# A change to a kernel

A Trainium2 kernel in raw Bass for eight cores. Each change is traced through the code before it is run; then its result is given, and at the end why.

## The inputs

From the reference program:

~~~python
D_MODEL = 1024
BATCH = 8
SEQ = 2048
DEPTH = 2
MIX_WIDTH = D_MODEL // 2
RET_HEADS = 4
RET_V_DIM = MIX_WIDTH // RET_HEADS
RET_QK_DIM = RET_V_DIM // 2
RET_CHUNK = 128
SC_WIDTH = MIX_WIDTH
SC_KERNEL = 3
CF_WIDTH = MIX_WIDTH
CF_KERNEL = 31
N_BRANCH = 3
D_FF = int(round(8 * D_MODEL / 3 / 256)) * 256
FFN_KERNEL = 3
ROPE_BASE = 10000.0
EPS = 1e-6
IN_SIZES = [RET_HEADS * RET_QK_DIM, RET_HEADS * RET_QK_DIM, MIX_WIDTH, MIX_WIDTH,
            SC_WIDTH, SC_WIDTH, SC_WIDTH, CF_WIDTH, CF_WIDTH, N_BRANCH * D_MODEL]
IN_WIDTH = sum(IN_SIZES)
def setup_inputs(seed: int = 0) -> dict:
    key = jax.random.key(seed)
    ks = jax.random.split(key, 20)
    f32 = jnp.float32
    def w(k, shape, fan_in):
        return jax.random.normal(k, shape, f32) * (fan_in ** -0.5)
    def gain(k, shape):
        return 1.0 + 0.02 * jax.random.normal(k, shape, f32)
    def small(k, shape):
        return 0.01 * jax.random.normal(k, shape, f32)
    L = DEPTH
    return {
        "x": jax.random.normal(ks[0], (BATCH, SEQ, D_MODEL), f32),
        "norm_mix_pre": gain(ks[1], (L, D_MODEL)),
        "norm_mix_post": gain(ks[2], (L, D_MODEL)),
        "norm_ffn_pre": gain(ks[3], (L, D_MODEL)),
        "norm_ffn_post": gain(ks[4], (L, D_MODEL)),
        "w_in": w(ks[5], (L, D_MODEL, IN_WIDTH), D_MODEL),
        "w_ret_out": w(ks[6], (L, MIX_WIDTH, D_MODEL), MIX_WIDTH),
        "sc_conv_w": w(ks[7], (L, SC_KERNEL, SC_WIDTH), SC_KERNEL),
        "w_sc_out": w(ks[8], (L, SC_WIDTH, D_MODEL), SC_WIDTH),
        "cf_conv_w": w(ks[9], (L, CF_KERNEL, CF_WIDTH), CF_KERNEL),
        "cf_conv_b": small(ks[10], (L, CF_WIDTH)),
        "cf_ln_g": gain(ks[11], (L, CF_WIDTH)),
        "cf_ln_b": small(ks[12], (L, CF_WIDTH)),
        "w_cf_out": w(ks[13], (L, CF_WIDTH, D_MODEL), CF_WIDTH),
        "w_o": w(ks[14], (L, D_MODEL, D_MODEL), D_MODEL),
        "w_up": w(ks[15], (L, D_MODEL, 2 * D_FF), D_MODEL),
        "ffn_conv_w": w(ks[16], (L, FFN_KERNEL, 2 * D_FF), FFN_KERNEL),
        "w_down": w(ks[17], (L, D_FF, D_MODEL), D_FF),
    }
~~~

## The kernel

This version passes the check below. Parts that the changes do not touch are left out, as marked.

~~~python
import numpy as np
import concourse.bass as bass
import concourse.mybir as mybir
from concourse.bass_utils import run_bass_kernel_spmd
F32 = mybir.dt.float32
BF16 = mybir.dt.bfloat16
AF = mybir.ActivationFunctionType
ALU = mybir.AluOpType
D = 1024
SEQ = 2048
NL = 2
NFF = 22
# ... lines 13 to 18 stand in the diff
NCST = 1186
def _blk(w):
    K, n = w.shape
# ... lines 22 to 32 left out
    for name, kc, n in blocks:
# ... lines 34 to 67 left out
    for name, kc, n in blocks:
# ... lines 69 to 71 left out
def prep_pv(inp, l):
    pv = np.zeros((128, NPV), np.float32)
# ... lines 74 to 113 left out
class Sem:
    def __init__(self, nc, name):
        self.name = name
        self.h = nc.alloc_semaphore(name=name)
        self.n = 0
        self.at = {}
    def inc(self, key, by=1):
        self.n += by
        self.at[key] = self.n
        return by
    def note(self, key):
        self.at[key] = self.n
    def count(self, key):
        return self.at.get(key, 0)
class Sketch:
    def wait_ge(self, *a):
        return self
    def then_inc(self, *a):
        return self
# ... lines 133 to 140 left out
    def wait_ge(self, sem, key):
        v = sem.count(key)
        if self.past.get(sem.name, 0) < v:
            self.past[sem.name] = v
            self.e.wait_ge(sem.h, v)
class Banks:
    def __init__(self, first):
        self.first = first
        self.at = {}
# ... lines 150 to 154 left out
    def take(self, key, sem, freed_key, n=1, at=None):
        if at is None:
            if n == 2:
                self.g += self.g % 2
            at = self.g % self.size
            self.g += n
        free = self.freed[at:at + n]
        self.freed[at:at + n] = [(sem, freed_key)] * n
        self.at[key] = at
        return at, (free[0] if n == 1 else free)
def build():
# ... lines 166 to 169 left out
    pv_d = nc.dram_tensor("pv", [128, NL, NPV], F32, kind="ExternalInput").ap()
# ... lines 171 to 174 left out
    X = nc.alloc_sbuf_tensor("X", [128, 8, D], F32)
    HT = nc.alloc_sbuf_tensor("HT", [128, 8, 1024], BF16)
    RING = nc.alloc_sbuf_tensor("RING", [128, RING_B // 2], BF16)
    CST = nc.alloc_sbuf_tensor("CST", [128, NCST], F32)
    PV = nc.alloc_sbuf_tensor("PVt", [128, NL, NPV], F32)
    GPOST = nc.alloc_sbuf_tensor("GPOST", [128, D], F32)
    GPRE = nc.alloc_sbuf_tensor("GPRE", [128, D], F32)
# ... lines 182 to 188 stand in the diff
    HC = nc.alloc_sbuf_tensor("HC", [128, 2, NFF, 2], F32)
    HCT = nc.alloc_sbuf_tensor("HCT", [128, 2, NFF], F32)
    SM = nc.alloc_sbuf_tensor("SMALL", [128, 64], F32)
    NRM = nc.alloc_sbuf_tensor("NRM", [128, 4, 8], F32)
    HALF = nc.alloc_sbuf_tensor("HALF", [128, 4], F32)
    PS = nc.alloc_psum_tensor("PS", [128, 8, 512], F32)
    ARENA = nc.alloc_sbuf_tensor("arena", [128, 105 * 512], BF16)
    def place(kb, shape, dtype):
        n = int(np.prod(shape))
        o = int(kb * 512)
        a = ARENA[:, o:o + n * (2 if dtype == F32 else 1)]
        if dtype == F32:
            a = a.bitcast(F32)
        if len(shape) == 1:
            return a
        if len(shape) == 2:
            return a.rearrange("p (a b) -> p a b", a=shape[0])
        return a.rearrange("p (a b c) -> p a b c", a=shape[0], b=shape[1])
# ... lines 207 to 213 stand in the diff
    ON, AA = [place(60 + 2 * i, [512], F32) for i in range(2)], [place(64 + i, [512], BF16) for i in range(2)]
    PJ, BJ = [place(66 + 3 * i, [1026], BF16) for i in range(2)], [place(72 + 2 * i, [1024], BF16) for i in range(2)]
    DGS = [place(76 + i, [3, 128], BF16) for i in range(2)]
    G, CB = place(78, [4, 1056], BF16), [place(24 + 2 * j, [1024], BF16) for j in range(4)]
# ... lines 218 to 224 left out
    WD, ACTT = place(0, [NFF, 1024], BF16), place(44, [NFF, 1024], BF16)
    ACC = [[place(88 + 8 * i + 4 * gv, [1024], F32) for gv in range(2)] for i in range(2)]
    PN = {"f": [place(76 + 4 * i, [1024], F32) for i in range(2)], "m": [place(88 + 4 * i, [1024], F32) for i in range(2)]}
    HN = {"f": [place(84 + 2 * i, [1024], BF16) for i in range(2)], "m": [place(96 + 2 * i, [1024], BF16) for i in range(2)]}
    SQ = {"f": [place(72 + 2 * i, [1024], BF16) for i in range(2)], "m": [place(100 + 2 * i, [1024], BF16) for i in range(2)]}
# ... lines 230 to 232 left out
    NS = 4
    stream = [(s, name) for s in range(NS) for name, _, _ in blocks if not name.startswith("wd")]
    block_no = {b: i for i, b in enumerate(stream)}
    lies, over = [], []
# ... lines 237 to 242 left out
        over.append(max([j for j in range(i) if lies[j][0] < top + size and lies[j][1] > top], default=-1))
# ... lines 244 to 249 left out
    with nc.cleanup_on_exit():
        id_in, cst_in, pv_in, wd_in = Sem(nc, "id_in"), Sem(nc, "cst_in"), Sem(nc, "pv_in"), Sem(nc, "wd_in")
        gpost_in, gpre_in = Sem(nc, "gpost_in"), Sem(nc, "gpre_in")
        x_in = [Sem(nc, "x_in%d" % i) for i in range(8)]
        rope_in = [Sem(nc, "rope_in%d" % i) for i in range(2)]
# ... lines 255 to 260 stand in the diff
        ln_pool, ln_act, mrg_act, post_act, up_act = Sem(nc, "ln_pool"), Sem(nc, "ln_act"), Sem(nc, "mrg_act"), Sem(nc, "post_act"), Sem(nc, "up_act")
        cst_dve = Sem(nc, "cst_dve")
        pre_dve, qk_dve, ret_dve, sc_dve = Sem(nc, "pre_dve"), Sem(nc, "qk_dve"), Sem(nc, "ret_dve"), Sem(nc, "sc_dve")
# ... lines 264 to 270 stand in the diff
                pre_pool, post_pool, ret_pool, up_pool, ln_pool]
        banks = Banks((cst_in, "none"))
        def bank(key):
            return PS[:, banks.at[key], :]
# ... lines 275 to 281 left out
        HS = [0, 2, 1, 3]
        def tensor_prog(pe):
            def block_ready(s, name):
                i = block_no[(s, name)]
                pe.wait_ge(ring_in[i % 8], i)
            def ht_ready(s, sub, t):
                pe.wait_ge(pre_act, (s, sub, t, "ht"))
            def transposes(s, sub, t, spare=None):
                k = (s, sub, t)
                if spare is None:
                    b, free = banks.take(("tr",) + k, pre_act, k + ("ht",))
                    pe.wait_ge(*free)
                else:
                    banks.at[("tr",) + k] = spare
                pe.wait_ge(pre_dve, k + ("hn",))
                for kc in range(8):
                    tr = pe.e.transpose(out=bank_w(("tr",) + k)[:, kc * 128:(kc + 1) * 128], in_=HN[sub][t % 2][:, kc * 128:(kc + 1) * 128],
                                        identity=IDB[:])
                tr.then_inc(pre_mm.h, pre_mm.inc(k))
            def qk(s, which, pt):
                W = ring(s, which)
                block_ready(s, which)
                ht_ready(s, "m", pt * 4 + 3)
                key = (s, which, pt)
                b, free = banks.take(("qk",) + key, qk_act, key, 2)
                for f in free:
                    pe.wait_ge(*f)
                for c in range(2):
                    for kc in range(8):
                        t = pe.e.matmul(PS[:, b + c, :], lhsT=W[:, kc, c * 128:(c + 1) * 128],
                                        rhs=HT[:, kc, pt * 512:(pt + 1) * 512], start=kc == 0, stop=kc == 7)
                t.then_inc(qk_mm.h, qk_mm.inc(key))
                if pt == 1:
                    qk_mm.note(("block", block_no[(s, which)]))
            def ret_vg(s, i):
                tok = slice(i * 128, (i + 1) * 128)
# ... lines 318 to 325 left out
                t.then_inc(ret_mm.h, ret_mm.inc(k + ("v",)))
# ... lines 327 to 331 left out
                t.then_inc(ret_mm.h, ret_mm.inc(k + ("g",)))
            def ret_scores(s, i):
                tok = slice(i * 128, (i + 1) * 128)
# ... lines 335 to 337 left out
                pe.wait_ge(qk_dve, (s, "rope", "k", i // 4))
                for c in range(2):
                    t = pe.e.transpose(out=bank_b(("kt",) + k)[:, c * 128:(c + 1) * 128], in_=KT[:, c, tok], identity=IDB[:])
                t.then_inc(ret_mm.h, ret_mm.inc(k + ("kt",)))
# ... lines 342 to 344 left out
                pe.wait_ge(qk_dve, (s, "rope", "q", i // 4))
                for h in range(4):
                    o = HS[h]
                    rows = slice((h % 2) * 64, (h % 2) * 64 + 64)
                    t = pe.e.matmul(bank(("s%d" % (o // 2),) + k)[:, (o % 2) * 128:(o % 2) * 128 + 128],
                                    lhsT=KT[rows, h // 2, tok], rhs=QT[rows, h // 2, tok], start=True, stop=True)
                t.then_inc(ret_mm.h, ret_mm.inc(k + ("s",)))
            def ret_out(s, i):
                l, hf = s % 2, s // 2
                n = hf * 8 + i
                tok = slice(i * 128, (i + 1) * 128)
                k = (s, i)
                for ab in range(2):
                    b, free = banks.take(("o%d" % ab,) + k, ret_act, k + ("on",), at=6 + ab)
                    pe.wait_ge(*free)
                pe.wait_ge(ret_act, k + ("v",))
                pe.wait_ge(ret_dve, k + ("sm1",))
# ... lines 362 to 375 stand in the diff
                    pe.wait_ge(*free)
                    pe.wait_ge(ret_dve, k + ("kz",))
# ... lines 378 to 380 left out
                    t.then_inc(ret_mm.h, ret_mm.inc(k + ("kv",)))
            def ret_tail(s, i):
# ... lines 383 to 385 left out
                pe.wait_ge(ret_dve, k + ("aa",))
                for k4 in range(4):
                    t = pe.e.transpose(out=bank_b(("at",) + k)[:, k4 * 128:(k4 + 1) * 128],
                                       in_=AA[i % 2][:, k4 * 128:(k4 + 1) * 128], identity=IDB[:])
# ... lines 390 to 396 stand in the diff
                        cf_front(s, 0, 1)
                        qk(s, "k", 1)
# ... lines 399 to 443 left out
                    sc_tail(s, j)
                sc_mm.note(("end", s))
# ... lines 446 to 451 stand in the diff
                    if c == 1:
                        banks.freed[b] = (cf_act, key)
                    pe.wait_ge(*free)
                    for kc in range(8):
                        t = pe.e.matmul(PS[:, b, :], lhsT=W[:, kc, c * 128:(c + 1) * 128],
                                        rhs=HT[:, kc, pt * 512:(pt + 1) * 512], start=kc == 0, stop=kc == 7)
                    t.then_inc(cf_mm.h, cf_mm.inc(key))
                if pt == 1:
                    cf_mm.note(("block", block_no[(s, "cf%d" % j)]))
            def cf_conv(s, j):
                for pt in range(2):
# ... lines 463 to 465 left out
                    pe.wait_ge(sh_in[j], s)
# ... lines 467 to 531 left out
            def up(s):
                def take(j):
                    at = []
                    for gv in range(2):
                        b, free = banks.take(("up", s, j, gv), up_dve, (s, j, gv), 2)
                        for f in free:
                            pe.wait_ge(*f)
                        at.append(b)
                    return at
                def half(at, j, gv, pt):
                    W = ring(s, "up%d" % j)
                    for kc in range(8):
                        u = pe.e.matmul(PS[:, at[gv] + pt, :], lhsT=W[:, kc, gv * 128:(gv + 1) * 128],
                                        rhs=HT[:, kc, pt * 512:(pt + 1) * 512], start=kc == 0, stop=kc == 7)
                    if pt == 1:
# ... lines 547 to 559 stand in the diff
                transposes(s, "f", late[1], spare[1])
                half(at[1], 1, 1, 0)
                ht_ready(s, "f", late[0])
# ... lines 563 to 573 left out
            def down(s):
                for t in range(8):
                    k = (s + 1, "m", t)
# ... lines 577 to 588 stand in the diff
                y_mm.note(("down", s))
            pe.wait_ge(cst_dve, "idb")
            for t in range(4):
                transposes(0, "m", t)
            for s in range(NS):
# ... lines 594 to 600 stand in the diff
                sc(s)
                merge(s)
                wo(s)
                up(s)
                down(s)
        def scalar_prog(act):
            def square_y(k):
# ... lines 608 to 613 stand in the diff
                s, sub, t = k
                if s in (0, 2) and sub == "m":
# ... lines 616 to 623 stand in the diff
                act.wait_ge(pre_mm, k)
                act.e.activation(out=HT[:, :, t * 128:(t + 1) * 128], in_=bank_w(("tr",) + k).rearrange("p (a b) -> p a b", b=128),
                                 func=AF.Copy).then_inc(pre_act.h, pre_act.inc(k + ("ht",)))
            def boundary(s, sub, lag):
                for t in range(8):
                    square_y((s, sub, t))
                    if s < NS:
                        if t >= 1:
                            square_x((s, sub, t - 1))
                        if t >= lag:
                            evict((s, sub, t - lag))
                if s < NS:
                    square_x((s, sub, 7))
# ... lines 637 to 652 stand in the diff
                act.wait_ge(ret_mm, (s, i - 2, "kv"))
                act.e.activation(out=VB[i % 2], in_=bank(("v",) + k), func=AF.Copy).then_inc(ret_act.h, ret_act.inc(k + ("v",)))
                act.wait_ge(ret_mm, k + ("g",))
                act.wait_ge(ret_dve, (s, i - 2, "aa"))
                act.e.activation(out=SG[i % 2], in_=bank(("g",) + k), func=AF.Silu).then_inc(ret_act.h, ret_act.inc(k + ("g",)))
            def ret_norm(s, i):
# ... lines 659 to 667 stand in the diff
                k = (s, i)
                act.wait_ge(ret_mm, k + ("at",))
                act.e.activation(out=ART[:, :, i * 128:(i + 1) * 128], in_=bank_b(("at",) + k).rearrange("p (k n) -> p k n", n=128),
                                 func=AF.Copy).then_inc(ret_act.h, ret_act.inc(k + ("art",)))
# ... lines 672 to 682 left out
            def cf_front(s, j, pt):
                key = (s, j, pt, 1)
                act.wait_ge(cf_mm, key)
                if j > 0:
                    act.wait_ge(cf_dve, (s, j - 1, pt))
                act.e.activation(out=SB[pt], in_=bank(("cf",) + key), func=AF.Tanh, scale=0.5).then_inc(cf_act.h, cf_act.inc(key))
# ... lines 689 to 694 stand in the diff
                    act.wait_ge(cf_mm, key + ("u",))
                    act.e.activation(out=CB[j][:, sl], in_=bank(("cf",) + key + ("u",)), func=AF.Identity, bias=bias
                                     ).then_inc(cf_act.h, cf_act.inc(key + ("cb",)))
                    act.e.activation(out=CSQ[j][:, sl], in_=bank(("cf",) + key + ("u",)), func=AF.Square, bias=bias
                                     ).then_inc(cf_act.h, cf_act.inc(key + ("csq",)))
            def ln_mean(s):
                act.wait_ge(ln_mm, (s, "m"))
                act.e.activation(out=MU, in_=pair(("ln", s, "m")), func=AF.Copy).then_inc(ln_act.h, ln_act.inc((s, "mu")))
                act.e.activation(out=RSTD, in_=pair(("ln", s, "m")), func=AF.Square).then_inc(ln_act.h, ln_act.inc((s, "msq")))
            def ln_root(s):
# ... lines 705 to 707 left out
                act.e.activation(out=RSTD, in_=RSTD, func=AF.Exp, scale=-0.5).then_inc(ln_act.h, ln_act.inc((s, "rstd")))
# ... lines 709 to 713 left out
            def merge(s):
                for f in range(8):
                    for pt in range(2):
                        for br in range(3):
# ... lines 718 to 720 left out
                            act.e.activation(out=SGM[br], in_=bank(("mg",) + key), func=AF.Tanh, scale=0.5).then_inc(mrg_act.h, mrg_act.inc(key))
            def up(s):
                l, hf = s % 2, s // 2
                for j in range(NFF):
                    for gv, col in ((0, PV_FGW), (1, PV_FVW)):
                        key = (s, j, gv)
                        act.wait_ge(up_mm, key)
                        act.wait_ge(up_pool, (s, j - 2))
# ... lines 729 to 734 left out
                    act.e.activation(out=ACC[j % 2][0], in_=ACC[j % 2][0], func=AF.Silu).then_inc(up_act.h, up_act.inc((s, j, "s")))
            for t in range(8):
                square_x((0, "m", t))
# ... lines 738 to 757 stand in the diff
                        cf_front(s, (i + 1) // 2, (i + 1) % 2)
                    elif i == 7:
                        cf_conv(s, 0)
# ... lines 761 to 778 left out
        def vector_prog(dve):
            def post_gain(k):
                s, sub, t = k
                dve.wait_ge(gpost_in, (s, sub))
                dve.wait_ge(y_mm, k)
                dve.wait_ge(post_act, k)
                dve.e.tensor_tensor(out=PN[sub][t % 2], in0=pair(("y",) + k), in1=GPOST[:], op=ALU.mult
                                    ).then_inc(post_dve.h, post_dve.inc(k + ("t",)))
            def post_add(k):
                s, sub, t = k
                dve.wait_ge(post_pool, k)
                dve.wait_ge(post_dve, k + ("t",))
                dve.e.scalar_tensor_tensor(out=X[:, t, :], in0=PN[sub][t % 2], scalar=NRM[:, 1, t:t + 1], in1=X[:, t, :],
                                           op0=ALU.mult, op1=ALU.add).then_inc(post_dve.h, post_dve.inc(k + ("x",)))
            def pre(k):
# ... lines 794 to 799 stand in the diff
                for t in range(8):
                    post_gain((s, sub, t))
                    post_add((s, sub, t))
                    if s < NS and t >= 1:
                        pre((s, sub, t - 1))
                if s < NS:
# ... lines 806 to 826 stand in the diff
                    xi = CST[:, C_XI:C_XI + 256].rearrange("p (c n) -> p c n", n=128)
                    dve.e.tensor_tensor(out=QXT[:, :, cols].rearrange("p c (r n) -> p c r n", n=128),
                                        in0=QT[:, :, cols].rearrange("p c (r n) -> p c r n", n=128),
                                        in1=xi.unsqueeze(2).to_broadcast([128, 2, 4, 128]), op=ALU.mult
                                        ).then_inc(qk_dve.h, qk_dve.inc((s, "qx", pt)))
            def ret_front(s, i):
# ... lines 833 to 835 left out
                dve.wait_ge(ret_mm, k + ("kt",))
                dve.wait_ge(ret_mm, (s, i - 2, "kv"))
                dve.e.tensor_tensor(out=KZ[i % 2], in0=bank_b(("kt",) + k)[:, 0:256], in1=zsfull, op=ALU.mult
                                    ).then_inc(ret_dve.h, ret_dve.inc(k + ("kz",)))
                dve.wait_ge(ret_mm, k + ("s",))
                dve.wait_ge(ret_mm, (s, i - 2, "o"))
                for ab in range(2):
                    dve.e.tensor_tensor(out=SMK[i % 2][:, ab * 256:(ab + 1) * 256], in0=bank(("s%d" % ab,) + k)[:, 0:256],
                                        in1=dmask[:, ab * 256:(ab + 1) * 256], op=ALU.mult
                                        ).then_inc(ret_dve.h, ret_dve.inc(k + ("sm%d" % ab,)))
            def ret_state(s, i):
# ... lines 847 to 852 stand in the diff
                        dve.wait_ge(ret_dve, ("state", s))
                    else:
                        dve.wait_ge(ret_dve, (s, i - 1, "rb"))
                    for p in range(2):
                        for jj in range(2):
                            rows = slice(jj * 64, (jj + 1) * 64)
                            t = dve.e.scalar_tensor_tensor(
                                out=RS[rows, l, p, :], in0=RS[rows, l, p, :], scalar=CST[rows, C_GC + p:C_GC + p + 1],
                                in1=bank(("kv",) + k)[rows, p * 256 + jj * 128:p * 256 + (jj + 1) * 128], op0=ALU.mult, op1=ALU.add)
# ... lines 862 to 879 stand in the diff
                dve.wait_ge(ret_dve, k + ("mv",))
                dve.wait_ge(ret_pool, k + ("rstd",))
                dve.e.scalar_tensor_tensor(out=SM[:, 12:16], in0=mv3[:, :, 0], scalar=-1.0, in1=SM[:, 4:8], op0=ALU.mult, op1=ALU.mult
                                           ).then_inc(ret_dve.h, ret_dve.inc(k + ("nmr",)))
                dve.wait_ge(ret_act, k + ("on",))
                dve.wait_ge(ret_act, k + ("g",))
                dve.wait_ge(ret_mm, (s, i - 2, "at"))
                dve.e.tensor_tensor(out=AA[i % 2], in0=ON[i % 2], in1=SG[i % 2], op=ALU.mult).then_inc(ret_dve.h, ret_dve.inc(k + ("aa",)))
# ... lines 888 to 915 left out
            def cf_taps(s):
                l = s % 2
                dve.wait_ge(cf_mm, (s - 1, 3, 1, "u"))
                dve.wait_ge(qk_dve, (s, "rope", "q", 1))
# ... lines 920 to 924 left out
            def cf_front(s, j, pt):
                l, hf = s % 2, s // 2
                if pt == 0:
                    dve.e.memset(G[:, j, 1054:1056], 0.0)
                    if hf == 0:
                        dve.e.memset(G[:, j, 0:30], 0.0)
                    else:
                        dve.e.tensor_copy(out=G[:, j, 0:30], in_=GH[:, l, j, :])
                key = (s, j, pt)
                dve.wait_ge(cf_mm, key + (0,))
                dve.wait_ge(cf_act, key + (1,))
                dve.e.scalar_tensor_tensor(out=G[:, j, 30 + pt * 512:30 + (pt + 1) * 512], in0=SB[pt], scalar=1.0, in1=bank(("cf",) + key + (0,)),
                                           op0=ALU.add, op1=ALU.mult).then_inc(cf_dve.h, cf_dve.inc(key))
                if pt == 1:
                    dve.wait_ge(cf_dve, (s, j, 1))
                    dve.e.tensor_copy(out=GH[:, l, j, :], in_=G[:, j, 1024:1054]).then_inc(cf_dve.h, cf_dve.inc((s, j, "gh")))
# ... lines 941 to 968 left out
            def halos(s):
# ... lines 970 to 972 left out
                dve.wait_ge(up_act, (s - 2, NFF - 1, 1))
# ... lines 974 to 981 left out
            def up(s):
# ... lines 983 to 986 left out
                for j in range(NFF):
                    for gv, col in ((0, PV_FGW), (1, PV_FVW)):
# ... lines 989 to 992 left out
                        dve.e.scalar_tensor_tensor(out=acc[:, 1:1024], in0=u[:, 0:1023], scalar=PV[:, l, c + 1:c + 2], in1=acc[:, 1:1024],
                                                   op0=ALU.mult, op1=ALU.add).then_inc(up_dve.h, up_dve.inc(key + (1,)))
# ... lines 995 to 1004 left out
            dve.e.memset(RB[:], 0.0).then_inc(ret_dve.h, ret_dve.inc(("state", 0)))
            ret_dve.note(("state", 1))
            dve.wait_ge(id_in, "id")
# ... lines 1008 to 1011 left out
            dve.wait_ge(cst_in, "cst")
            for s in range(NS):
# ... lines 1014 to 1036 stand in the diff
                            dve.wait_ge(pv_in, "pv")
                    elif i == 2:
                        cf_taps(s)
# ... lines 1040 to 1051 left out
        def pool_prog(pool):
            loaded = [0]
# ... lines 1054 to 1068 left out
            def load(i):
                s, name = stream[i]
                o, kc, n = offs[name]
                lo, hi = lies[i]
                if over[i] >= 0:
                    pool.wait_ge(*used(over[i]))
                if i >= 8:
                    pool.wait_ge(*used(i - 8))
# ... lines 1077 to 1086 stand in the diff
                pool.e.tensor_tensor(out=dst, in0=dst, in1=HALF[:, 0:n], op=ALU.pow).then_inc(sem.h, sem.inc(key))
            def root_y(k):
                t = k[2]
                pool.wait_ge(post_act, k)
                root(NRM[:, 1, t:t + 1], NRM[:, 0, t:t + 1], 1, post_pool, k, 4 * EPS if k[1] == "f" else EPS)
            def root_x(k):
                t = k[2]
                pool.wait_ge(pre_act, k + ("ss",))
                root(NRM[:, 3, t:t + 1], NRM[:, 2, t:t + 1], 1, pre_pool, k)
            def boundary(s, sub):
                for t in range(8):
                    root_y((s, sub, t))
                    if s < NS and t >= 1:
                        root_x((s, sub, t - 1))
                if s < NS:
                    root_x((s, sub, 7))
# ... lines 1103 to 1111 stand in the diff
                for i in range(8):
                    if i == 1:
                        load_after(block_no[(s, "k")])
                    elif i == 2:
                        load_after(block_no[(s, "q")])
                    pool.wait_ge(ret_dve, (s, i, "mv"))
# ... lines 1118 to 1120 left out
                for j in range(4):
# ... lines 1122 to 1124 left out
                    pool.e.tensor_tensor(out=LNT[j % 2], in0=LNT[j % 2], in1=RSTD, op=ALU.mult).then_inc(ln_pool.h, ln_pool.inc((s, j)))
                for f in range(8):
                    load_after(block_no[(s, "gb%d" % f)])
                boundary(s, "f")
                load_after(block_no[(s, "wo1")])
# ... lines 1130 to 1137 stand in the diff
                                         in_=wst_d[s % 2, :, o:o + 2048].rearrange("p (a b) -> p a b", b=512)
                                         ).then_inc(wd_in.h, wd_in.inc((s, c), 16))
                    pool.wait_ge(up_act, (s, j, "s"))
                    pool.wait_ge(up_dve, (s, j, 1))
                    pool.e.tensor_tensor(out=ACTT[:, j, :], in0=ACC[j % 2][1], in1=ACC[j % 2][0], op=ALU.mult
                                         ).then_inc(up_pool.h, up_pool.inc((s, j)))
                load_after(block_no[(s, "up%d" % (NFF - 1))])
                boundary(s + 1, "m")
        def sync_prog(sp):
            def x_load(s, t):
                n = s // 2 * 8 + t
                sp.e.dma_start(out=X[:, t, :], in_=x_d[n * 128:(n + 1) * 128, :]).then_inc(x_in[t].h, x_in[t].inc(s, 16))
            def gains(s, sub):
                if sub == "f":
                    sp.e.dma_start(out=GPOST[:], in_=gbc_d[s % 2, 1]).then_inc(gpost_in.h, gpost_in.inc((s, sub), 16))
                    sp.e.dma_start(out=GPRE[:], in_=gbc_d[s % 2, 2]).then_inc(gpre_in.h, gpre_in.inc((s, sub), 16))
                    return
                if s > 0:
                    sp.e.dma_start(out=GPOST[:], in_=gbc_d[(s - 1) % 2, 3]).then_inc(gpost_in.h, gpost_in.inc((s, sub), 16))
                if s < NS:
                    sp.e.dma_start(out=GPRE[:], in_=gbc_d[s % 2, 0]).then_inc(gpre_in.h, gpre_in.inc((s, sub), 16))
            def rope(s, pt):
                c = s // 2 * 1024 + pt * 512
                sp.e.dma_start(out=ROPE[pt], in_=rope_d[:, :, c:c + 512].rearrange("t p n -> p t n")
                               ).then_inc(rope_in[pt].h, rope_in[pt].inc(s, 16))
            x_load(0, 0)
            gains(0, "m")
            sp.e.dma_start(out=ident_f, in_=cst_d[:, C_ID:C_ID + 128]).then_inc(id_in.h, id_in.inc("id", 16))
            for t in range(1, 4):
                x_load(0, t)
            rope(0, 0)
            for t in range(4, 8):
                x_load(0, t)
# ... lines 1171 to 1177 stand in the diff
                    sp.wait_ge(cf_dve, (s, j, "gh"))
                    for d in range(4):
                        for c in range(4):
                            sp.e.dma_start(out=SH[j][d * 32:(d + 1) * 32, c, :], in_=G[c * 32:(c + 1) * 32, j, d:d + 1052]
                                           ).then_inc(sh_in[j].h, sh_in[j].inc(s, 16))
                sp.wait_ge(pre_dve, (s, "f", 7, "hn"))
                gains(s + 1, "m")
                if s % 2 == 1:
                    for t in range(8):
                        n = s // 2 * 8 + t
                        sp.wait_ge(post_dve, (s + 1, "m", t, "x"))
                        sp.e.dma_start(out=out_d[n * 128:(n + 1) * 128, :], in_=X[:, t, :]).then_inc(out_sent[t].h, out_sent[t].inc(s, 16))
                        if s + 1 < NS:
                            sp.wait_ge(out_sent[t], s)
                            x_load(s + 1, t)
                if s + 1 < NS:
                    sp.wait_ge(y_mm, ("down", s))
                    rope(s + 1, 0)
                    rope(s + 1, 1)
            for t in range(8):
                sp.wait_ge(out_sent[t], NS - 1)
        for prog in (tensor_prog, scalar_prog, vector_prog, pool_prog, sync_prog):
            prog(Eng(Sketch()))
        for s in sems:
# ... lines 1202 to 1222 left out
def kernel(**inputs):
# ... lines 1224 to 1226 left out
    pv = np.ascontiguousarray(np.stack([prep_pv(inputs, l) for l in range(NL)], axis=1))
# ... lines 1228 to 1236 left out
~~~

## The check

Each version is built for the chip and then run in the instruction-level simulator with its race detector on. The run must end, and the outputs must be finite and agree with the reference within bounds. A version can fail by a data race, a semaphore race, a deadlock, NaN or inf, wrong values, a read of memory that it has not written, or a refusal by the build. The simulator fills memory that was never written with NaN and refuses most reads of bytes that still belong to an earlier tile.

## Change 1, to the kernel above

~~~diff
--- before.py
+++ after.py
@@ -13,6 +13,7 @@
 EPS = 1e-6
 RING_B = 32 * 1024
 LAG = {"m": 3, "f": 2}
+WD_AT = (1, 2, 4, 6, 7, 9, 11, 12, 14, 16, 17)
 PV_MIXPRE, PV_FFNPRE, PV_SCW, PV_CFW, PV_CFB, PV_LNG, PV_LNB, PV_FGW, PV_FVW = 0, 8, 16, 28, 156, 160, 164, 168, 234
 NPV = 300
 C_ID, C_DM, C_XI, C_ZS, C_GC, C_DL = 0, 128, 640, 896, 1152, 1154
@@ -182,7 +183,7 @@
     IDB = nc.alloc_sbuf_tensor("IDB", [128, 128], BF16)
     ONEC = nc.alloc_sbuf_tensor("ONEC", [128, 128], BF16)
     RS = nc.alloc_sbuf_tensor("RS", [128, NL, 2, 128], F32)
-    RB = nc.alloc_sbuf_tensor("RB", [128, NL, 2, 128], BF16)
+    RB = nc.alloc_sbuf_tensor("RB", [128, NL, 2, 256], BF16)
     PH = nc.alloc_sbuf_tensor("PH", [128, NL, 4, 2], BF16)
     GH = nc.alloc_sbuf_tensor("GH", [128, NL, 4, 30], BF16)
     FH = nc.alloc_sbuf_tensor("FH", [128, NL, 2, NFF, 2], F32)
@@ -207,7 +208,7 @@
     ART, AST, ACFT = place(0, [4, 1024], BF16), place(8, [4, 1024], BF16), place(16, [4, 1024], BF16)
     QT, KT, QXT = place(24, [2, 1024], BF16), place(28, [2, 1024], BF16), place(32, [2, 1024], BF16)
     ROPE = [place(66, [2, 512], F32), place(36, [2, 512], F32)]
-    T1, PQ = [place(40 + 4 * i, [2, 512], F32) for i in range(2)], [place(8 + 4 * i, [2, 512], F32) for i in range(2)]
+    PR, PX = [place(40 + 4 * i, [2, 512], F32) for i in range(2)], [place(8 + 4 * i, [2, 512], F32) for i in range(2)]
     CX, SB = [place(48 + 2 * i, [512], F32) for i in range(2)], [place(48 + 2 * i, [512], F32) for i in range(2)]
     VB, SG = [place(52 + i, [512], BF16) for i in range(2)], [place(54 + i, [512], BF16) for i in range(2)]
     KZ, SMK = [place(56 + i, [256], BF16) for i in range(2)], [place(58 + i, [512], BF16) for i in range(2)]
@@ -255,6 +256,7 @@
         ring_in = [Sem(nc, "ring_in%d" % i) for i in range(8)]
         out_sent = [Sem(nc, "out_sent%d" % i) for i in range(8)]
         sh_in = [Sem(nc, "sh_in%d" % i) for i in range(4)]
+        px_in = [Sem(nc, "px_in%d" % i) for i in range(2)]
         pre_mm, qk_mm, ret_mm, sc_mm = Sem(nc, "pre_mm"), Sem(nc, "qk_mm"), Sem(nc, "ret_mm"), Sem(nc, "sc_mm")
         cf_mm, ln_mm, mrg_mm, y_mm, up_mm = Sem(nc, "cf_mm"), Sem(nc, "ln_mm"), Sem(nc, "mrg_mm"), Sem(nc, "y_mm"), Sem(nc, "up_mm")
         pre_act, qk_act, ret_act, sc_act, cf_act = Sem(nc, "pre_act"), Sem(nc, "qk_act"), Sem(nc, "ret_act"), Sem(nc, "sc_act"), Sem(nc, "cf_act")
@@ -264,7 +266,7 @@
         cf_dve, ln_dve, mrg_dve, post_dve = Sem(nc, "cf_dve"), Sem(nc, "ln_dve"), Sem(nc, "mrg_dve"), Sem(nc, "post_dve")
         up_dve = Sem(nc, "up_dve")
         pre_pool, post_pool, ret_pool, up_pool = Sem(nc, "pre_pool"), Sem(nc, "post_pool"), Sem(nc, "ret_pool"), Sem(nc, "up_pool")
-        sems = [id_in, cst_in, pv_in, wd_in, gpost_in, gpre_in, *x_in, *rope_in, *ring_in, *out_sent, *sh_in,
+        sems = [id_in, cst_in, pv_in, wd_in, gpost_in, gpre_in, *x_in, *rope_in, *ring_in, *out_sent, *sh_in, *px_in,
                 pre_mm, qk_mm, ret_mm, sc_mm, cf_mm, ln_mm, mrg_mm, y_mm, up_mm,
                 pre_act, qk_act, ret_act, sc_act, cf_act, ln_act, mrg_act, post_act, up_act,
                 cst_dve, pre_dve, qk_dve, ret_dve, sc_dve, cf_dve, ln_dve, mrg_dve, post_dve, up_dve,
@@ -362,14 +364,14 @@
                 if n > 0:
                     pe.wait_ge(ret_dve, before(s, i) + ("rb",))
                     pe.wait_ge(qk_dve, (s, "qx", i // 4))
-                for h in range(4):
-                    o = HS[h]
-                    rows = slice((h % 2) * 64, (h % 2) * 64 + 64)
-                    out = bank(("o%d" % (o // 2),) + k)[:, (o % 2) * 128:(o % 2) * 128 + 128]
-                    t = pe.e.matmul(out, lhsT=SMK[i % 2][:, o * 128:(o + 1) * 128], rhs=VB[i % 2][:, h * 128:(h + 1) * 128],
-                                    start=True, stop=n == 0)
+                for p in range(2):
+                    out = bank(("o%d" % p,) + k)
                     if n > 0:
-                        t = pe.e.matmul(out, lhsT=QXT[rows, h // 2, tok], rhs=RB[rows, l, h // 2, :], start=False, stop=True)
+                        pe.e.matmul(out[:, 0:256], lhsT=QXT[:, p, tok], rhs=RB[:, l, p, :], start=True, stop=False)
+                    for h in (2 * p, 2 * p + 1):
+                        cols = slice((h % 2) * 128, (h % 2) * 128 + 128)
+                        t = pe.e.matmul(out[:, cols], lhsT=SMK[i % 2][:, HS[h] * 128:(HS[h] + 1) * 128],
+                                        rhs=VB[i % 2][:, h * 128:(h + 1) * 128], start=n == 0, stop=n == 0 or h % 2 == 1)
                 t.then_inc(ret_mm.h, ret_mm.inc(k + ("o",)))
                 if n < 15:
                     b, free = banks.take(("kv",) + k, ret_dve, k + ("rs",))
@@ -390,7 +392,6 @@
                 t.then_inc(ret_mm.h, ret_mm.inc(k + ("at",)))
             def ret(s):
                 banks.size = 6
-                cf_front(s, 0, 0)
                 for i in range(8):
                     ret_vg(s, i)
                     if i == 0:
@@ -446,6 +447,7 @@
             def cf_front(s, j, pt):
                 W = ring(s, "cf%d" % j)
                 block_ready(s, "cf%d" % j)
+                ht_ready(s, "m", pt * 4 + 3)
                 for c in range(2):
                     key = (s, j, pt, c)
                     b, free = banks.take(("cf",) + key, cf_dve, (s, j, pt))
@@ -547,13 +549,14 @@
                         u.then_inc(up_mm.h, up_mm.inc((s, j, gv)))
                         if gv == 1:
                             up_mm.note(("block", block_no[(s, "up%d" % j)]))
-                at = [take(0), take(1)]
-                spare = [at[1][0] + 1, at[1][1] + 1, at[1][0] + 1]
+                at = [take(0)]
                 late = list(range(8 - LAG["m"], 8))
                 ht_ready(s, "f", 3)
                 block_ready(s, "up0")
                 half(at[0], 0, 0, 0)
                 half(at[0], 0, 1, 0)
+                at.append(take(1))
+                spare = [at[1][0] + 1, at[1][1] + 1, at[1][0] + 1]
                 transposes(s, "f", late[0], spare[0])
                 block_ready(s, "up1")
                 half(at[1], 1, 0, 0)
@@ -577,12 +580,15 @@
                     b, free = banks.take(("y",) + k, post_dve, k + ("t",), 2)
                     for f in free:
                         pe.wait_ge(*f)
-                    pe.wait_ge(up_pool, (s, NFF - 1))
+                    if t == 0:
+                        order = [(h, kc) for h in range(2) for kc in range(NFF - 1)] + [(0, NFF - 1), (1, NFF - 1)]
+                    else:
+                        order = [(h, kc) for h in range(2) for kc in range(NFF)]
                     pe.wait_ge(wd_in, (s, 10))
-                    for h in range(2):
-                        for kc in range(NFF):
-                            y = pe.e.matmul(PS[:, b + h, :], lhsT=ACTT[:, kc, t * 128:(t + 1) * 128], rhs=WD[:, kc, h * 512:(h + 1) * 512],
-                                            start=kc == 0, stop=kc == NFF - 1)
+                    for h, kc in order:
+                        pe.wait_ge(up_pool, (s, max(kc, NFF - 2)))
+                        y = pe.e.matmul(PS[:, b + h, :], lhsT=ACTT[:, kc, t * 128:(t + 1) * 128], rhs=WD[:, kc, h * 512:(h + 1) * 512],
+                                        start=kc == 0, stop=kc == NFF - 1)
                     y.then_inc(y_mm.h, y_mm.inc(k))
                     if s + 1 < NS and t >= LAG["f"]:
                         transposes(s + 1, "m", t - LAG["f"])
@@ -594,7 +600,10 @@
                 qk(s, "k", 0)
                 transposes(s, "m", 6 if s > 0 else 4)
                 qk(s, "q", 0)
-                for t in range(7 if s > 0 else 5, 8):
+                if s == 0:
+                    transposes(s, "m", 5)
+                cf_front(s, 0, 0)
+                for t in range(7 if s > 0 else 6, 8):
                     transposes(s, "m", t)
                 ret(s)
                 ln(s)
@@ -608,6 +617,7 @@
                 t = k[2]
                 act.wait_ge(y_mm, k)
                 act.wait_ge(post_act, (k[0], k[1], t - 2))
+                act.wait_ge(pre_act, (k[0], k[1], t - 2, "ss"))
                 act.e.activation(out=SQ[k[1]][t % 2], in_=pair(("y",) + k), func=AF.Square, scale=1.0 / 32.0,
                                  accum_out=NRM[:, 0, t:t + 1]).then_inc(post_act.h, post_act.inc(k))
             def square_x(k):
@@ -616,8 +626,9 @@
                     act.wait_ge(x_in[t], s)
                 else:
                     act.wait_ge(post_dve, k + ("x",))
-                act.wait_ge(pre_mm, (s, sub, t - 2))
-                act.e.activation(out=HN[sub][t % 2], in_=X[:, t, :], func=AF.Square, scale=1.0 / 32.0,
+                act.wait_ge(post_act, k)
+                act.wait_ge(pre_act, (s, sub, t - 2, "ss"))
+                act.e.activation(out=SQ[sub][t % 2], in_=X[:, t, :], func=AF.Square, scale=1.0 / 32.0,
                                  accum_out=NRM[:, 2, t:t + 1]).then_inc(pre_act.h, pre_act.inc(k + ("ss",)))
             def evict(k):
                 s, sub, t = k
@@ -637,16 +648,13 @@
                     if sub == "f":
                         for t in range(8 - lag, 8):
                             evict((s, sub, t))
-            def exchange(s, which, pt):
+            def qk(s, which, pt):
                 key = (s, which, pt)
-                w = 0 if which == "k" else 1
                 b = banks.at[("qk",) + key]
-                act.wait_ge(qk_dve, key + (0,))
+                act.wait_ge(qk_mm, key)
                 if pt == 1:
                     act.wait_ge(qk_dve, (s, "rope", which, 0))
-                for r in range(4):
-                    a = act.e.activation(out=PQ[w][(r ^ 1) * 32:(r ^ 1) * 32 + 32], in_=PS[r * 32:(r + 1) * 32, b:b + 2, :], func=AF.Copy)
-                a.then_inc(qk_act.h, qk_act.inc(key))
+                act.e.activation(out=PR[0 if which == "k" else 1], in_=PS[:, b:b + 2, :], func=AF.Copy).then_inc(qk_act.h, qk_act.inc(key))
             def ret_front(s, i):
                 k = (s, i)
                 act.wait_ge(ret_mm, k + ("v",))
@@ -659,9 +667,8 @@
                 k = (s, i)
                 act.wait_ge(ret_dve, k + ("nmr",))
                 for h in range(4):
-                    o = HS[h]
                     a = act.e.activation(out=ON[i % 2][:, h * 128:(h + 1) * 128],
-                                         in_=bank(("o%d" % (o // 2),) + k)[:, (o % 2) * 128:(o % 2) * 128 + 128],
+                                         in_=bank(("o%d" % (h // 2),) + k)[:, (h % 2) * 128:(h % 2) * 128 + 128],
                                          func=AF.Identity, scale=SM[:, 4 + h:5 + h], bias=SM[:, 12 + h:13 + h])
                 a.then_inc(ret_act.h, ret_act.inc(k + ("on",)))
             def ret_tail(s, i):
@@ -689,6 +696,7 @@
             def cf_conv(s, j):
                 l = s % 2
                 bias = PV[:, l, PV_CFB + j:PV_CFB + j + 1]
+                act.wait_ge(pv_in, "pv")
                 for pt in range(2):
                     key = (s, j, pt)
                     sl = slice(pt * 512, (pt + 1) * 512)
@@ -738,20 +746,20 @@
                 if 1 <= t <= 4:
                     evict((0, "m", t - 1))
             for s in range(NS):
+                qk(s, "k", 0)
                 evict((s, "m", 6 if s > 0 else 4))
-                exchange(s, "k", 0)
-                for t in range(7 if s > 0 else 5, 8):
+                qk(s, "q", 0)
+                if s == 0:
+                    evict((s, "m", 5))
+                cf_front(s, 0, 0)
+                for t in range(7 if s > 0 else 6, 8):
                     evict((s, "m", t))
-                exchange(s, "q", 0)
-                if s == 0:
-                    act.wait_ge(pv_in, "pv")
-                cf_front(s, 0, 0)
                 for i in range(8):
                     ret_front(s, i)
                     if i == 0:
                         cf_front(s, 0, 1)
-                        exchange(s, "k", 1)
-                        exchange(s, "q", 1)
+                        qk(s, "k", 1)
+                        qk(s, "q", 1)
                     if i >= 1:
                         ret_norm(s, i - 1)
                     if 1 <= i < 7:
@@ -794,6 +802,7 @@
                 s, sub, t = k
                 dve.wait_ge(pre_pool, k)
                 dve.wait_ge(gpre_in, (s, sub))
+                dve.wait_ge(pre_mm, (s, sub, t - 2))
                 dve.e.scalar_tensor_tensor(out=HN[sub][t % 2], in0=X[:, t, :], scalar=NRM[:, 3, t:t + 1], in1=GPRE[:],
                                            op0=ALU.mult, op1=ALU.mult).then_inc(pre_dve.h, pre_dve.inc(k + ("hn",)))
             def boundary(s, sub):
@@ -806,21 +815,19 @@
                     pre((s, sub, 7))
             def cosine(s, which, pt):
                 key = (s, which, pt)
-                b = banks.at[("qk",) + key]
+                w = 0 if which == "k" else 1
                 dve.wait_ge(rope_in[pt], s)
-                dve.wait_ge(qk_mm, key)
-                dve.e.tensor_tensor(out=T1[0 if which == "k" else 1], in0=PS[:, b:b + 2, :],
-                                    in1=ROPE[pt][:, 0, :].unsqueeze(1).to_broadcast([128, 2, 512]), op=ALU.mult
+                dve.wait_ge(px_in[w], (s, pt))
+                dve.e.tensor_tensor(out=PR[w], in0=PR[w], in1=ROPE[pt][:, 0, :].unsqueeze(1).to_broadcast([128, 2, 512]), op=ALU.mult
                                     ).then_inc(qk_dve.h, qk_dve.inc(key + (0,)))
             def sine(s, which, pt):
                 key = (s, which, pt)
                 w, dst = (0, KT) if which == "k" else (1, QT)
                 cols = slice(pt * 512, (pt + 1) * 512)
-                dve.wait_ge(qk_act, key)
-                dve.e.tensor_tensor(out=PQ[w], in0=PQ[w], in1=ROPE[pt][:, 1, :].unsqueeze(1).to_broadcast([128, 2, 512]), op=ALU.mult
+                dve.e.tensor_tensor(out=PX[w], in0=PX[w], in1=ROPE[pt][:, 1, :].unsqueeze(1).to_broadcast([128, 2, 512]), op=ALU.mult
                                     ).then_inc(qk_dve.h, qk_dve.inc(key + (1,)))
                 dve.wait_ge(qk_dve, key + (1,))
-                dve.e.tensor_tensor(out=dst[:, :, cols], in0=T1[w], in1=PQ[w], op=ALU.add
+                dve.e.tensor_tensor(out=dst[:, :, cols], in0=PR[w], in1=PX[w], op=ALU.add
                                     ).then_inc(qk_dve.h, qk_dve.inc((s, "rope", which, pt)))
                 if which == "q":
                     dve.wait_ge(qk_dve, (s, "rope", which, pt))
@@ -847,6 +854,16 @@
                 l, hf = s % 2, s // 2
                 n = hf * 8 + i
                 k = (s, i)
+                dve.wait_ge(ret_mm, k + ("o",))
+                dve.wait_ge(ret_act, (s, i - 1, "on"))
+                for h in range(4):
+                    t = dve.e.bn_stats(out=SM[:, 40 + h * 6:46 + h * 6],
+                                       in_=bank(("o%d" % (h // 2),) + k)[:, (h % 2) * 128:(h % 2) * 128 + 128])
+                t.then_inc(ret_dve.h, ret_dve.inc(k + ("bst",)))
+                dve.wait_ge(ret_dve, k + ("bst",))
+                for h in range(4):
+                    t = dve.e.bn_aggr(out=SM[:, 20 + h * 2:22 + h * 2], in_=SM[:, 40 + h * 6:46 + h * 6])
+                t.then_inc(ret_dve.h, ret_dve.inc(k + ("mv",)))
                 if n < 15:
                     dve.wait_ge(ret_mm, k + ("kv",))
                     if i == 0:
@@ -862,18 +879,10 @@
                     t.then_inc(ret_dve.h, ret_dve.inc(k + ("rs",)))
                     dve.wait_ge(ret_dve, k + ("rs",))
                     dve.wait_ge(ret_mm, k + ("o",))
-                    dve.e.tensor_copy(out=RB[:, l], in_=RS[:, l]).then_inc(ret_dve.h, ret_dve.inc(k + ("rb",)))
-                dve.wait_ge(ret_mm, k + ("o",))
-                dve.wait_ge(ret_act, (s, i - 1, "on"))
-                for h in range(4):
-                    o = HS[h]
-                    t = dve.e.bn_stats(out=SM[:, 40 + h * 6:46 + h * 6],
-                                       in_=bank(("o%d" % (o // 2),) + k)[:, (o % 2) * 128:(o % 2) * 128 + 128])
-                t.then_inc(ret_dve.h, ret_dve.inc(k + ("bst",)))
-                dve.wait_ge(ret_dve, k + ("bst",))
-                for h in range(4):
-                    t = dve.e.bn_aggr(out=SM[:, 20 + h * 2:22 + h * 2], in_=SM[:, 40 + h * 6:46 + h * 6])
-                t.then_inc(ret_dve.h, ret_dve.inc(k + ("mv",)))
+                    for jj in range(2):
+                        rows = slice(jj * 64, (jj + 1) * 64)
+                        t = dve.e.tensor_copy(out=RB[rows, l, :, jj * 128:(jj + 1) * 128], in_=RS[rows, l])
+                    t.then_inc(ret_dve.h, ret_dve.inc(k + ("rb",)))
             def ret_norm(s, i):
                 k = (s, i)
                 mv3 = SM[:, 20:28].rearrange("p (h t) -> p h t", t=2)
@@ -1014,23 +1023,22 @@
                 if s >= 2:
                     ret_dve.at[("state", s)] = ret_dve.count((s - 2, 7, "rb"))
                 cosine(s, "k", 0)
+                sine(s, "k", 0)
+                cf_front(s, 0, 0)
                 cosine(s, "q", 0)
-                sine(s, "k", 0)
                 sine(s, "q", 0)
-                cf_front(s, 0, 0)
                 for i in range(8):
                     if i == 0:
                         cf_front(s, 0, 1)
-                        cosine(s, "k", 1)
                     ret_front(s, i)
-                    if i == 0:
-                        sine(s, "k", 1)
                     if i >= 1:
                         ret_norm(s, i - 1)
                     if 1 <= i < 7:
                         cf_front(s, (i + 1) // 2, (i + 1) % 2)
                     ret_state(s, i)
                     if i == 0:
+                        cosine(s, "k", 1)
+                        sine(s, "k", 1)
                         cosine(s, "q", 1)
                         sine(s, "q", 1)
                         if s == 0:
@@ -1077,10 +1085,11 @@
                 pool.e.dma_start(out=RING[:, lo // 2:hi // 2].rearrange("p (a b) -> p a b", b=512),
                                  in_=wst_d[s % 2, :, o:o + kc * n].rearrange("p (a b) -> p a b", b=512)
                                  ).then_inc(ring_in[i % 8].h, ring_in[i % 8].inc(i, 16))
-            def load_after(done):
-                while loaded[0] < len(stream) and max(over[loaded[0]], loaded[0] - 8) <= done:
+            def load_after(done, most=99):
+                while most > 0 and loaded[0] < len(stream) and max(over[loaded[0]], loaded[0] - 8) <= done:
                     load(loaded[0])
                     loaded[0] += 1
+                    most -= 1
             def root(dst, src, n, sem, key, eps=EPS):
                 pool.e.tensor_scalar(out=dst, in0=src, scalar1=eps, scalar2=None, op0=ALU.add).then_inc(sem.h, sem.inc(key + ("eps",)))
                 pool.wait_ge(sem, key + ("eps",))
@@ -1103,9 +1112,8 @@
             pool.e.memset(HALF[:], -0.5).then_inc(ret_pool.h, ret_pool.inc("half"))
             pool.wait_ge(ret_pool, "half")
             for t in range(8):
-                if t in (0, 1, 4, 5, 6):
-                    load(loaded[0])
-                    loaded[0] += 1
+                if t == 0 or t >= 2:
+                    load_after(-1, 1)
                 root_x((0, "m", t))
             load_after(-1)
             for s in range(NS):
@@ -1130,8 +1138,8 @@
                 for j in range(NFF):
                     if j > 0:
                         load_after(block_no[(s, "up%d" % (j - 1))])
-                    if j % 2 == 1:
-                        c = j // 2
+                    if j in WD_AT:
+                        c = WD_AT.index(j)
                         o = offs["wd%d" % c][0]
                         pool.wait_ge(y_mm, ("block", block_no[(s, "wo1")]))
                         pool.e.dma_start(out=WD[:, 2 * c:2 * c + 2, :].rearrange("p k (a b) -> p (k a) b", b=512),
@@ -1171,7 +1179,17 @@
             sp.e.dma_start(out=CST[:, C_DM:], in_=cst_d[:, C_DM:]).then_inc(cst_in.h, cst_in.inc("cst", 16))
             rope(0, 1)
             sp.e.dma_start(out=PV[:], in_=pv_d).then_inc(pv_in.h, pv_in.inc("pv", 16))
+            def exchange(s, which, pt):
+                w = 0 if which == "k" else 1
+                sp.wait_ge(qk_act, (s, which, pt))
+                for r in range(4):
+                    sp.e.dma_start(out=PX[w][(r ^ 1) * 32:(r ^ 1) * 32 + 32], in_=PR[w][r * 32:(r + 1) * 32]
+                                   ).then_inc(px_in[w].h, px_in[w].inc((s, pt), 16))
             for s in range(NS):
+                exchange(s, "k", 0)
+                exchange(s, "q", 0)
+                exchange(s, "k", 1)
+                exchange(s, "q", 1)
                 sp.wait_ge(pre_dve, (s, "m", 7, "hn"))
                 gains(s, "f")
                 for j in range(4):
~~~

### Trace

1. Hunks, in order.
- `WD_AT`: 11 trip numbers.
- `RB` widens from 128 to 256 columns per pair.
- `T1, PQ` become `PR, PX` at the same addresses.
- Semaphores `px_in[0..1]` are added.
- PE `ret_out`: heads 0,1 go to bank `o0` and 2,3 to `o1`; one K=128 matmul per pair reads `RB`.
- PE `cf_front(s,0,0)` moves before the last transposes and gains an `ht_ready`.
- `up`: `take(1)` moves later. `down`: per-kc `up_pool` waits, new order for t=0.
- ACT: the Square of X goes to `SQ`, not `HN`; `exchange` becomes the copy `qk`; `pv_in` wait moves to `cf_conv`.
- DVE: `pre` gains a `pre_mm` wait; cosine and sine work on `PR`/`PX`; `bn_stats` moves ahead of the state update; `RB` is written in two blocks.
- Pool: `load_after(done, most)`, WD chunks at `WD_AT`. SP: `exchange` by four DMAs.

2. Space. `RB` grows 1 KiB.
- X 32768, HT 16384, RING 32768, GPOST and GPRE 8192, arena 107520: 197632.
- CST 4744 and PV 2400: 204776.
- IDB and ONEC 512, RS 2048, RB 2048: 209384.
- PH 32, GH 480, FH 704, HC 352, HCT 176, SM 256, NRM 128, HALF 16: 211528.
- The Trainium skill's SBUF page puts the usable space at about 208 KiB; about 1,200 bytes are left.

3. Does the off-diagonal half of `RB` hold anything but zero? `dve.e.memset(RB[:], 0.0)` covers all 256 columns. The copies write `RB[rows, l, :, jj*128:(jj+1)*128]` from `RS[rows, l]`, both [64,2,128], so only rows 0-63 with columns 0-127 and rows 64-127 with columns 128-255 change. Head h uses rows (h%2)*64 of `QXT[:, h//2]`, so head 0 lands in columns 0-127 and head 1 in 128-255, the `cols` of its SMK product. Right values.

4. Does the accumulation in bank `o0` hold?
- For n>0: start=True over columns 0-255 sets every bit there; both SMK matmuls have start=False and add.
- For n=0: head 0 start=True, head 1 start=True in the same bank. The second clears head 0's bits, but the PSUM page says bits, not data, and nothing adds to head 0 later.
- stop is False on the even head for n>0; that page says the flag has no effect.
- All contractions are K=128, so no different row tiles share the bank. `ret_norm` and `bn_stats` both read bank `h//2`, column `h%2`; SMK still uses `HS[h]`, as the scores write it.

5. `ret_state` reordered: does `rs`, which frees the kv bank, now wait on something PE needs it for? `bn_stats` waits for `o`(i), issued before kv(i), and for `on`(i-1), already awaited by `ret_norm(s,i-1)` earlier on DVE. The rb copy keeps its wait for `o`(i), closing the write after PE's read of `RB`. No cycle.

6. Rotation, first trip (s=0, k, pt=0): ACT waits `qk_mm`, copies two banks into `PR[0]`, increments `qk_act`. SP waits that and sends four 32-partition blocks into `PX[0]`; `px_in[0]` reaches 64. `cosine` waits 64 before overwriting `PR[0]` in place, so the DMA source is intact. `sine` reads `PX` behind the same DVE wait; the add waits key+(1,), later on the semaphore than key+(0,). pt=1: ACT waits `(rope,k,0)`, which follows every reader of `PR[0]` and `PX[0]`; `px_in` goes to 128 only after 64 was consumed. Last trip s=3, pt=1: 512. No ambiguous count.

7. Those regions across stages: `PR` is 40-48 KiB (WD tail, ACTT 0 and 1), `PX` 8-16 (WD). The previous `down` reads them on PE; `qk_mm` comes from a later matmul, and matmuls complete in program order by the tensor-engine page. DVE lost its own `qk_mm` wait: are the unguarded memsets of `G` at 78 KiB, inside ACTT, still ordered? `cf_front` follows `cosine(s,"k",0)`, whose `px_in` wait chains through SP and ACT to `qk_mm`. Closed.

8. Deadlock with SP at the stage start? `exchange(s,"k",1)` needs ACT's `qk(s,"k",1)`, which needs PE's i=0 work and `(rope,k,0)`. None needs `gains(s,"f")` or the SH loads queued behind. Rope tables for s+1 are issued before the next exchange.

9. `cf_front` before `banks.size = 6`. For s=0, from size 8: transposes 0-3, qk k 4,5, transpose four 6, qk q 0,1, transpose five 2, cf 3,4, then 5 and 6. Bank 4 waits `qk_act`, 3 an eviction. Any cf bank among 6,7 in later stages is awaited by `take(at=6+p)`. HT tokens 0-511 are covered by `ht_ready(...3)`; `cf_front(s,0,1)` asks for tile 7.

10. `HN` and `SQ`. DVE is now the only writer of `HN`; `pre` waits `pre_mm` of t-2. At s=0, does `pre(7)`, waiting for transpose five, stall that transpose? It sits behind qk k, transpose four and qk q, none needing a cosine. At the f boundary `pre(7)` needs transpose five, in `up`, after `take(1)`; the last y bank is freed by `post_gain(7)`, before `pre(7)`. `SQ[t%2]`: `square_x(t)` waits `post_act`(t) and ss(t-2); `square_y(t+2)` waits ss(t). `SQ["f"]` at 72-76 lies in ACTT, written by Pool only after later ACT Silu results.

11. `down`, t=0: h0 kc 0-20, h1 kc 0-20, then kc 21 twice; the wait is up_pool(s,20), then (s,21). Each bank starts at kc=0 and the increment is on the final matmul. `WD_AT` covers chunks 0-10 by j=17, still behind the `wo1` wait. Pool makes at most seven early loads, then `load_after(-1)`; the guard keeps waits out of them.

12. `pv_in`: before `cf_conv` the printed ACT work reads no `PV`; `cf_front` uses a constant scale. Lines inside `sc`, `ret_scores` and the arena list are left out and decide nothing found here.

13. No fault was found. The riskiest new access is the in-place cosine over `PR` while the DMAs read it; `dve.wait_ge(px_in[w], (s, pt))` closes it. The forecast is a pass, with some doubt over the about 1,200 spare bytes and the stop flag on the even head.

Verdict before the run: it passes the check (chance of passing: 82 in 100).

### Result

The version passed the check. It also gave the right result on a Trainium2 chip.

## Why change 1 passed

A near version failed with a data race:

~~~text
RaceCondition: Single-core race (core 0)
READ(HT) without proper synchronization with prior op WRITE(HT) which is Activation instruction #19, but this READ is only synchronized with Activation instructions through #18.
Prior Instruction I-12915 : ACT Activation out=[dt.bfloat16@HT_set+896:[[8192, 128], [1024, 8], [1, 128]]] in=[dt.bfloat16@PS_set+6144:[[8192, 128], [1, 1024]], 0, 1, 0] func=ActivationFunctionType.Copy  update:S[pre_act]++1
[cut]
~~~

From that version to this one:

~~~diff
--- before.py
+++ after.py
@@ -448,4 +448,5 @@
                 W = ring(s, "cf%d" % j)
                 block_ready(s, "cf%d" % j)
+                ht_ready(s, "m", pt * 4 + 3)
                 for c in range(2):
                     key = (s, j, pt, c)
~~~

The change can most easily break at the second read of `HT` by `cf_front` on the PE. The copy that evicts tile 7 writes tokens 896 to 1023, and `cf_front(s, 0, 1)` reads tokens 512 to 1023 ahead of `qk(s, "k", 1)`, which has its own `ht_ready`. The rule, from the code and the message, is that a wait must cover the copy itself. Here that is `ht_ready(s, "m", pt * 4 + 3)`, tile 7 at pt=1.

Without that line, in the printed code only bank reuse orders the read. At s=0, counting the printed takes, `cf_front(0, 0, 0)` gets banks 3 and 4, tile 6 bank 5 and tile 7 bank 6. Bank 6 lies outside the later ring of size 6.

The near run agrees. Counted from the printed ACT program, Activation #18 is tile 6's copy and #19 tile 7's, writing `HT_set+896` from `PS_set+6144`, which is bank 6 at 1024 bf16 elements a bank. The message as printed names no reader. The one line that differs stands in `cf_front`, and only its pt=1 matmul reads tile 7 before `qk(s, "k", 1)` waits for it. Tile 6 was likely covered through bank 5 (the takes in `ret_vg` are left out).

Before the change tile 7 took bank 4, inside the ring, so its reuse likely supplied the wait. The transposes moving after `cf_front` took that away.

The trace in hindsight. The forecast was right. Step 9 decided it: it recounts the banks to "then 5 and 6" and closes the read with "`cf_front(s,0,1)` asks for tile 7". It did not say what would order that read otherwise, and step 13 ranked the in-place cosine over `PR` as riskier.

The recounts agree: 211528 bytes used and about 1,200 spare, `px_in` ending at 512, at most seven early loads, eleven WD chunks ending at j=17.

The pass and the chip result settle both open doubts, the spare bytes and the even head's stop flag. Step 12 sets aside left-out lines, and no conclusion rested on them.

To carry over. When a change moves matmuls ahead of the transposes that fill their operand, check that each read waits for the copy of the last tile it touches. A wait inherited from bank reuse can vanish when the bank numbers shift.
